# A change to a kernel

A Trainium2 kernel in Tile. Each change is traced through the code before it is run; then its result is given, and at the end why.

## The inputs

From the reference program:

~~~python
D_MODEL = 1024
BATCH = 1
SEQ = 1024
DEPTH = 2
D_MIX = 2 * D_MODEL
W_POOL = D_MIX // 4
W_FFT = D_MIX // 4
W_SSD = D_MIX // 4
W_ATTN = D_MIX - W_POOL - W_FFT - W_SSD
POOL_WINDOWS = (2, 4, 8, 16)
POOL_GC = W_POOL // len(POOL_WINDOWS)
SSD_HEAD_DIM = 64
SSD_HEADS = W_SSD // SSD_HEAD_DIM
SSD_GROUPS = 2
SSD_STATE = 128
CONV_K = 4
CONV_LEFT = 2
CONV_CH = W_SSD + 2 * SSD_GROUPS * SSD_STATE
CHUNK = 128
HEAD_DIM = 64
N_Q_HEADS = W_ATTN // HEAD_DIM
N_KV_HEADS = 2
Q_PER_KV = N_Q_HEADS // N_KV_HEADS
KV_W = N_KV_HEADS * HEAD_DIM
ROPE_AXIS_DIM = HEAD_DIM // 2
ROPE_THETA = 10000.0
GRID_W = 64
BLOCK_Q = CHUNK
N_META = 16
META_PAD = (-N_META) % CHUNK
NORM_EPS = 1e-6
SPLIT_SIZES = (W_POOL, W_POOL, W_FFT, W_FFT, CONV_CH, W_SSD, 2 * SSD_HEADS, W_ATTN, KV_W, KV_W, W_ATTN)
IN_COLS = sum(SPLIT_SIZES)
kernel_name = "hybrid_pool_fourier_ssd_gqa_encoder"
_drawn_inputs = setup_inputs
def setup_inputs(seed: int = 0) -> dict:
    key = jax.random.key(seed)
    ks = jax.random.split(key, 16)
    f32 = jnp.float32
    nrm = lambda k, shape, s: jax.random.normal(k, shape, f32) * s
    x = nrm(ks[0], (BATCH, SEQ, D_MODEL), 1.0)
    meta_tokens = nrm(ks[1], (N_META, D_MODEL), 1.0)
    norm_w = 1.0 + nrm(ks[2], (DEPTH, D_MODEL), 0.02)
    w_in = nrm(ks[3], (DEPTH, D_MODEL, IN_COLS), D_MODEL ** -0.5)
    w_out = nrm(ks[4], (DEPTH, D_MIX, D_MODEL), D_MIX ** -0.5)
    pool_w = nrm(ks[5], (DEPTH, len(POOL_WINDOWS), POOL_GC, POOL_GC), POOL_GC ** -0.5)
    pool_scale = 1.0 + nrm(ks[6], (DEPTH, W_POOL), 0.02)
    fourier_w = nrm(ks[7], (DEPTH, W_FFT, W_FFT), W_FFT ** -0.5)
    conv_w = nrm(ks[8], (DEPTH, CONV_K, CONV_CH), CONV_K ** -0.5)
    conv_b = nrm(ks[9], (DEPTH, CONV_CH), 0.02)
    dt0 = jnp.exp(jax.random.uniform(ks[10], (DEPTH, 2, SSD_HEADS), f32, np.log(1e-3), np.log(1e-1)))
    dt_bias = dt0 + jnp.log(-jnp.expm1(-dt0))
    a_log = jnp.log(jax.random.uniform(ks[11], (DEPTH, 2, SSD_HEADS), f32, 1.0, 16.0))
    d_skip = 1.0 + nrm(ks[12], (DEPTH, SSD_HEADS), 0.1)
    ssd_norm_w = 1.0 + nrm(ks[13], (DEPTH, W_SSD), 0.02)
    q_norm_w = 1.0 + nrm(ks[14], (DEPTH, HEAD_DIM), 0.02)
    k_norm_w = 1.0 + nrm(ks[15], (DEPTH, HEAD_DIM), 0.02)
    return {"x": x, "meta_tokens": meta_tokens, "norm_w": norm_w, "w_in": w_in, "w_out": w_out,
            "pool_w": pool_w, "pool_scale": pool_scale, "fourier_w": fourier_w,
            "conv_w": conv_w, "conv_b": conv_b, "dt_bias": dt_bias, "a_log": a_log,
            "d_skip": d_skip, "ssd_norm_w": ssd_norm_w, "q_norm_w": q_norm_w, "k_norm_w": k_norm_w}
def setup_inputs(seed=0):
    import zlib
    import numpy as np
    out = dict(_drawn_inputs(seed))
    spreads = {}
    factors = {'pool_scale': 8.0, 'conv_b': 2.744, 'ssd_norm_w': 4.53, 'q_norm_w': 8.0, 'k_norm_w': 8.0}
    for name, (base, spread) in spreads.items():
        noise = np.random.default_rng([zlib.crc32(name.encode()), seed]).standard_normal(out[name].shape)
        drawn = base * np.exp(spread * noise) if base else spread * noise
        out[name] = __import__('jax').numpy.asarray(drawn.astype(out[name].dtype))
    for name, factor in factors.items():
        out[name] = (out[name] * factor).astype(out[name].dtype)
    return out
~~~

## The kernel

This version passes the check below. Parts that the changes do not touch are left out, as marked.

~~~python
from contextlib import ExitStack
from itertools import islice
import numpy as np
import concourse.bass as bass
import concourse.tile as tile
from concourse import mybir
from concourse._compat import with_exitstack
F32 = mybir.dt.float32
F32R = mybir.dt.float32r
AF = mybir.ActivationFunctionType
ALU = mybir.AluOpType
AX = mybir.AxisListType
PSUM = bass.MemoryType.PSUM
DRAM = bass.MemoryType.DRAM
D = 1024
SEQ = 1024
NM = 16
L = NM + SEQ
DEPTH = 2
EPS = 1e-6
CH = [(0, 348), (348, 346), (694, 346)]
SLOT = 1056
QC = 104
NQ = L // QC
KT = 9
HALF = L // 2
KCH = [(0, 262), (262, 260)]
WINDOWS = (2, 4, 8, 16)
T_UP, T_GP, T_FA, T_FB, T_GF, T_XBC, T_Z, T_Q, T_K, T_V, T_GA = 0, 4, 8, 10, 12, 16, 24, 28, 32, 33, 34
NT = 38
V_NW, V_PS, V_CW, V_CB, V_SN, V_DS, V_QN, V_KN, V_DTB, V_AL = 0, 8, 12, 44, 52, 56, 60, 61, 62, 63
NV = 64
C_ID, C_BLK, C_MF, C_MB, C_RC, C_RC_END = 0, 128, 256, 360, 464, 464 + 96
NC = C_RC_END
MARKS = []
@with_exitstack
def hybrid_trunk(ctx: ExitStack, tc: tile.TileContext, io, out, depth=DEPTH, taps=None):
    nc = tc.nc
    taps = taps or {}
    def tap(name, ap, idx=None):
        if name in taps:
            nc.sync.dma_start(taps[name] if idx is None else taps[name][idx], ap)
    const = ctx.enter_context(tc.tile_pool(name="const", bufs=1))
    bigp = ctx.enter_context(tc.tile_pool(name="bigp", bufs=1))
    wp = ctx.enter_context(tc.tile_pool(name="wp", bufs=2))
    smp = ctx.enter_context(tc.tile_pool(name="smp", bufs=2))
    psp = ctx.enter_context(tc.tile_pool(name="psp", bufs=2, space=PSUM))
    drp = ctx.enter_context(tc.tile_pool(name="drp", bufs=1, space=DRAM))
    ct = const.tile([128, NC], F32, name="ct")
    nc.sync.dma_start(ct, io["consts"])
    vecs = const.tile([128, DEPTH * NV], F32, name="vecs")
# ... lines 52 to 54 left out
    ones = const.tile([128, 128], F32, name="ones")
    nc.vector.memset(ones, 1.0)
    epst = const.tile([128, 1], F32, name="epst")
    nc.vector.memset(epst, EPS)
    NBIG = 32
    WB = (3, 5)
    PB, LAG = 4, 2
    GK = 2
    FN = (10, 17, 17, 17, 27)
    PC = 8 // GK
    uid = [0]
    def nm(s):
        uid[0] += 1
        return f"{s}{uid[0]}"
    def big(dt=F32):
        return bigp.tile([128, SLOT], dt, name=nm("big"), tag="big", bufs=NBIG)
    SMB = {"n": 6, "q": 5, "s": 3}
    def sm(tag="n", dt=F32):
        return smp.tile([128, 348], dt, name=nm("sm" + tag), tag="sm" + tag, bufs=SMB[tag])
    def chunk_tile(tag, dt=F32):
        return wp.tile([128, 348], dt, name=nm(tag), tag=tag, bufs=PB)
    PSB = {"mm": 2, "sc": 3, "pv": 1, "xx": 2}
    def ps(tag):
        return psp.tile([128, 512], F32, name=nm("ps" + tag), tag=tag, bufs=PSB[tag])
    def f(ap):
        return ap.bitcast(F32)
    def split(hi, lo, src):
        nc.scalar.copy(hi, src)
        nc.vector.tensor_tensor(lo, src, f(hi), op=ALU.subtract)
    def mm3(out_ps, ah, al, bh, bl, start, stop):
        nc.tensor.matmul(out_ps, ah, bh, start=start, stop=False)
        nc.tensor.matmul(out_ps, ah, bl, start=False, stop=False)
        nc.tensor.matmul(out_ps, al, bh, start=False, stop=stop)
    def rstd(ssum, cw, n, tag="n"):
        lt = sm(tag)
        nc.scalar.activation(lt[:, :cw], ssum, AF.Ln, bias=epst, scale=1.0 / n)
        y = sm(tag)
        nc.scalar.activation(y[:, :cw], lt[:, :cw], AF.Exp, scale=-0.5)
        u = sm(tag)
        nc.scalar.activation(u[:, :cw], y[:, :cw], AF.Square)
        nc.vector.scalar_tensor_tensor(u[:, :cw], ssum, n * EPS, u[:, :cw], op0=ALU.add, op1=ALU.mult)
        nc.vector.tensor_scalar(u[:, :cw], u[:, :cw], -0.5 / n, 1.5, op0=ALU.mult, op1=ALU.add)
        nc.vector.tensor_tensor(y[:, :cw], y[:, :cw], u[:, :cw], op=ALU.mult)
        return y
    class S:
        pass
    def vec(l, col, n=1):
        return vecs[:, l * NV + col:l * NV + col + n]
    def prenorm(l, h):
        hh = [big(F32R) for _ in range(8)]
        hl = [big(F32R) for _ in range(8)]
        for c0, cw in CH:
            acc = [sm(), sm()]
            for d in range(4):
                for i, eng in ((0, nc.gpsimd), (1, nc.vector)):
                    sq = acc[i] if d == 0 else sm()
                    nc.scalar.activation(sq[:, :cw], h[4 * i + d][:, c0:c0 + cw], AF.Square)
                    if d:
                        eng.tensor_tensor(acc[i][:, :cw], acc[i][:, :cw], sq[:, :cw], op=ALU.add)
            ss = ps("xx")
            for i in range(2):
                nc.tensor.matmul(ss[:, :cw], ones, acc[i][:, :cw], start=(i == 0), stop=(i == 1))
            rs = rstd(ss[:, :cw], cw, D)
            for d in range(8):
                t = sm()
                nc.vector.scalar_tensor_tensor(t[:, :cw], h[d][:, c0:c0 + cw], vec(l, V_NW + d), rs[:, :cw], op0=ALU.mult, op1=ALU.mult)
                split(hh[d][:, c0:c0 + cw], hl[d][:, c0:c0 + cw], t[:, :cw])
        return hh, hl
    def wsplit(raws, cols=128):
        r = []
        for raw in raws:
            wh = wp.tile([128, 4, 128], F32R, name=nm("wh"), tag="wh", bufs=WB[1])
            wl = wp.tile([128, 4, 128], F32R, name=nm("wl"), tag="wl", bufs=WB[1])
            split(wh[:, :, :cols], wl[:, :, :cols], raw)
            r += [(wh[:, k, :cols], wl[:, k, :cols]) for k in range(4)]
        return r
    def wraw(src, cols=128):
        w = wp.tile([128, 4, 128], F32, name=nm("wr"), tag="wr", bufs=WB[0])
        nc.sync.dma_start(w[:, :, :cols], src)
        return w[:, :, :cols]
    def proj(s, w, evac, cols=128):
        for ci, (c0, cw) in enumerate(CH):
            p = ps("mm")
            for k in range(8):
                mm3(p[:cols, :cw], *w[k], s.hh[k][:, c0:c0 + cw], s.hl[k][:, c0:c0 + cw], k == 0, k == 7)
                if k % GK == GK - 1 and k < 7:
                    yield
            evac(ci, c0, cw, p[:cols, :cw])
            yield
    def win(l, t):
        return wsplit([wraw(io["w1"][l, t, :, 4 * i:4 * i + 4]) for i in range(2)])
    def proj_copy(s, w, off=0):
        t = big()
        yield from proj(s, w, lambda ci, c0, cw, p: nc.scalar.copy(t[:, off + c0:off + c0 + cw], p))
        return t
    def keep_raw(s, key, i, w, n, cols=128):
        if key not in s.gd:
            s.gd[key] = drp.tile([n, cols, L], F32, name=nm("gd"))
        def evac(ci, c0, cw, p):
            t = sm("s")
            nc.scalar.copy(t[:cols, :cw], p)
            nc.sync.dma_start(s.gd[key][i, :, c0:c0 + cw], t[:cols, :cw])
        yield from proj(s, w, evac, cols)
    def spill(l, s, t0, n, key):
        for i in range(n):
            yield from keep_raw(s, key, i, win(l, t0 + i), n)
    def spill_dt(l, s):
        yield from keep_raw(s, "dt", 0, wsplit([wraw(io["wdt"][l, :, k:k + 4], 40) for k in (0, 4)], 40), 1, 40)
    def spill_fft(l, s):
        for i in range(2):
            c = 1 - i
            for kind in range(2):
                raws = []
                for k in (0, 4):
                    a = wraw(io["w1"][l, T_FA + i, :, k:k + 4])
                    b = wraw(io["w1"][l, T_FB + i, :, k:k + 4])
                    r = (a, b)[kind]
                    nc.vector.tensor_tensor(r[:, :, c:], a[:, :, c:], b[:, :, c:], op=(ALU.add, ALU.subtract)[kind])
                    raws += wsplit([r])
                yield from keep_raw(s, "fft", 2 * i + kind, raws, 4)
    def silu_(tiles):
        for t in tiles:
            nc.scalar.activation(t[:, :L], t[:, :L], AF.Silu)
        tc.keep_in_program_order(nc.scalar.preload_act_table_set("natural_log_exp_and_others"))
        return tiles
    def gates(src, n0, n):
        g = [big() for _ in range(n)]
        for i in range(n):
            nc.sync.dma_start(g[i][:, :L], src[n0 + i])
        return silu_(g)
    def outproj(l, g, mixed, src, dst, keep=None):
        mh = [big(F32R) for _ in range(4)]
        ml = [big(F32R) for _ in range(4)]
        for c0, cw in CH:
            for k in range(4):
                if keep is None:
                    m = chunk_tile("pf")[:, :cw]
                    nc.sync.dma_start(m, mixed[k, :, c0:c0 + cw])
                else:
                    m = mixed[k][:, c0:c0 + cw]
                split(mh[k][:, c0:c0 + cw], ml[k][:, c0:c0 + cw], m)
        for d in range(8):
            rows = slice(d * 128, d * 128 + 128)
            w = wsplit([wraw(io["w2"][l, g, d])])
            if keep is not None and src is not None:
                nc.sync.dma_start(keep[d][:, :L], src[rows])
            for c0, cw in CH:
                if keep is None:
                    ht = chunk_tile("ph")[:, :cw]
                    nc.sync.dma_start(ht, src[rows, c0:c0 + cw])
                else:
                    ht = keep[d][:, c0:c0 + cw]
                p = ps("mm")
                for k in range(4):
                    mm3(p[:, :cw], *w[k], mh[k][:, c0:c0 + cw], ml[k][:, c0:c0 + cw], k == 0, k == 3)
                nc.vector.tensor_tensor(ht, ht, p[:, :cw], op=ALU.add)
                if dst is not None and keep is None:
                    nc.sync.dma_start(dst[rows, c0:c0 + cw], ht)
                yield
            if dst is not None and keep is not None:
                skip = L - dst.shape[1]
                nc.sync.dma_start(dst[rows], keep[d][:, skip:L])
    def pool_group(l, s, g):
        w = WINDOWS[g]
        u = big()
        nc.vector.memset(u[:, 0:8], 0.0)
        nc.vector.memset(u[:, 8 + L:16 + L], 0.0)
        nc.sync.dma_start(u[:, 8:8 + L], s.gd["u"][g])
        yield
        if g % 2 == 0:
            s.gp = gates(s.gd["p"], g, 2)
            yield
        gt = s.gp[g % 2]
        pw = sm()[:, :128]
        nc.sync.dma_start(pw, io["pool_w"][l, g])
        pws = sm(dt=F32R)
        pwh, pwl = pws[:, :128], pws[:, 128:256]
        split(pwh, pwl, pw)
        cur, m = u, 1
        while m < w:
            nxt = big()
            if m == 1:
                a, b = 1, 0
                lo, n = 1, L + 15
            else:
                a, b = m // 2, -(m // 2)
                lo, n = m, L + 16 - 2 * m
            nc.gpsimd.tensor_tensor(nxt[:, lo:lo + n], cur[:, lo - (1 if m == 1 else m // 2):lo - (1 if m == 1 else m // 2) + n], cur[:, lo + (0 if m == 1 else m // 2):lo + (0 if m == 1 else m // 2) + n], op=ALU.add)
            cur, m = nxt, 2 * m
        rc = ct[:, C_RC + 24 * g:C_RC + 24 * g + 24]
        e0, e1 = w // 2, w // 2 - 1
        nc.vector.tensor_tensor(cur[:, 8:8 + e0], cur[:, 8:8 + e0], rc[:, 0:e0], op=ALU.mult)
        if e1:
            nc.vector.tensor_tensor(cur[:, 8 + L - e1:8 + L], cur[:, 8 + L - e1:8 + L], rc[:, 12:12 + e1], op=ALU.mult)
        for c0, cw in CH:
            d = sm()
            nc.vector.scalar_tensor_tensor(d[:, :cw], cur[:, 8 + c0:8 + c0 + cw], 1.0 / w, u[:, 8 + c0:8 + c0 + cw], op0=ALU.mult, op1=ALU.subtract)
            dh, dl = sm(dt=F32R), sm(dt=F32R)
            split(dh[:, :cw], dl[:, :cw], d[:, :cw])
            p = ps("xx")
            mm3(p[:, :cw], pwh, pwl, dh[:, :cw], dl[:, :cw], True, True)
            o = sm("s")
            nc.vector.scalar_tensor_tensor(o[:, :cw], p[:, :cw], vec(l, V_PS + g), gt[:, c0:c0 + cw], op0=ALU.mult, op1=ALU.mult)
            nc.sync.dma_start(s.md["p"][g, :, c0:c0 + cw], o[:, :cw])
            yield
    def fft_tables(l, s):
        cc = big()
        nc.sync.dma_start(cc[:, :1026], io["cc"])
        t = [big() for _ in range(4)]
        cN = t[2][0:1, 512:512 + 257]
        nc.sync.dma_start(cN, io["cn"])
        a = [t[i][:, 0:512] for i in range(4)]
        nc.vector.memset(t[2][0:1, 0:512], 0.0)
        wn = t[3][0:1, 512:1024]
        nc.sync.dma_start(a[0], io["fw"][l, 0])
        nc.sync.dma_start(a[1], io["fw"][l, 1])
        nc.sync.dma_start(t[2][1:128, 0:512], io["fw"][l, 2, 1:128])
        nc.sync.dma_start(a[3], io["fw"][l, 3])
        nc.sync.dma_start(wn, io["fw"][l, 2, 0:1])
        we = [t[0][:, 512:1024], t[1][:, 512:1024]]
        wo = [a[2], a[3]]
        for i in range(2):
            nc.vector.tensor_tensor(we[i], a[i], a[2 + i], op=ALU.add)
            nc.vector.tensor_tensor(wo[i], a[i], a[2 + i], op=ALU.subtract)
        s.m1, s.m2 = [], []
        for c in range(2):
            p = ps("xx")
            for m in range(2):
                nc.tensor.matmul(p, cc[:, m * 257 + c * 128:m * 257 + c * 128 + 128], we[m], start=(m == 0), stop=False)
            nc.tensor.matmul(p, cN[:, c * 128:c * 128 + 128], wn, start=False, stop=True)
            o = big(F32R)
            split(o[:, 0:512], o[:, 512:1024], p)
            s.m1.append(o)
        for c in range(2):
            p = ps("xx")
            for m in range(2):
                nc.tensor.matmul(p, cc[:, 514 + m * 256 + c * 128:514 + m * 256 + c * 128 + 128], wo[m], start=(m == 0), stop=(m == 1))
            o = big(F32R)
            split(o[:, 0:512], o[:, 512:1024], p)
            s.m2.append(o)
        p = ps("xx")
        for m in range(2):
            nc.tensor.matmul(p[0:1, :], cc[:, m * 257 + 256:m * 257 + 257], we[m], start=(m == 0), stop=False)
        nc.tensor.matmul(p[0:1, :], cN[:, 256:257], wn, start=False, stop=True)
        s.mn = big(F32R)[0:1, :1024]
        split(s.mn[:, 0:512], s.mn[:, 512:1024], p[0:1, :])
        yield
    def fft_fold(l, s):
        s.fe, s.fo = [], []
        for i in range(2):
            for kind in range(2):
                u = big()
                nc.sync.dma_start(u[:, :L], s.gd["fft"][2 * i + kind])
                fo = big()
                if kind == 0:
                    nc.vector.tensor_copy(fo[:, 0:HALF + 1], u[:, 0:HALF + 1])
                    nc.vector.tensor_tensor(fo[:, 1:HALF], u[:, 1:HALF], u[:, HALF + 1:L][:, ::-1], op=ALU.add)
                else:
                    nc.vector.memset(fo[:, 0:1], 0.0)
                    nc.vector.tensor_tensor(fo[:, 1:HALF], u[:, 1:HALF], u[:, HALF + 1:L][:, ::-1], op=ALU.subtract)
                    if i == 0:
                        y = big()[0:1, 0:HALF + 1]
                        nc.vector.tensor_copy(y, u[0:1, 0:HALF + 1])
                        nc.vector.tensor_tensor(y[:, 1:HALF], u[0:1, 1:HALF], u[0:1, HALF + 1:L][:, ::-1], op=ALU.add)
                        ny = big(F32R)
                        s.nyh, s.nyl = ny[0:1, 0:HALF + 1], ny[0:1, 528:528 + HALF + 1]
                        split(s.nyh, s.nyl, y)
                n = HALF + 1 - kind
                r = big(F32R)
                split(r[:, 0:n], r[:, 528:528 + n], fo[:, 0:n])
                (s.fe, s.fo)[kind].append(r)
                yield
    def fft_inner(l, s):
        s.uc, s.us = [], []
        for n in range(5):
            n0 = n * 128
            for kind in range(2):
                nn = min(128, HALF + 1 - kind - n0)
                src, m = ((s.fe, s.m1), (s.fo, s.m2))[kind]
                p = ps("xx")
                for c in range(2):
                    mm3(p[:nn], src[c][:, n0:n0 + nn], src[c][:, 528 + n0:528 + n0 + nn], m[c][:, 0:512], m[c][:, 512:1024], c == 0, c == 1 and kind == 1)
                if kind == 0:
                    mm3(p[:nn], s.nyh[:, n0:n0 + nn], s.nyl[:, n0:n0 + nn], s.mn[:, 0:512], s.mn[:, 512:1024], False, True)
                o = big(F32R)
                split(o[:nn, 0:512], o[:nn, 512:1024], p[:nn])
                (s.uc, s.us)[kind].append(o)
            yield
    def fft_outer(l, s):
        y = [big() for _ in range(4)]
        for ki, (k0, kw) in enumerate(KCH):
            tab = []
            for n in range(5):
                t = big(F32R)
                nc.gpsimd.dma_start(t[:, :1048], io["dl"][ki, n])
                tab.append(t)
            for d in range(4):
                pa, pb = ps("xx"), ps("xx")
                for kind, p in ((0, pa), (1, pb)):
                    u = (s.uc, s.us)[kind]
                    for n in range(5):
                        nn = min(128, HALF + 1 - kind - n * 128)
                        mm3(p[:, :kw], u[n][:nn, d * 128:d * 128 + 128], u[n][:nn, 512 + d * 128:512 + d * 128 + 128],
                            tab[n][:nn, 524 * kind:524 * kind + kw], tab[n][:nn, 524 * kind + 262:524 * kind + 262 + kw], n == 0, n == 4)
                a = sm()
                nc.scalar.copy(a[:, :kw], pa[:, :kw])
                w = min(kw, HALF + 1 - k0)
                nc.vector.tensor_tensor(y[d][:, k0:k0 + w], a[:, :w], pb[:, :w], op=ALU.subtract)
                r0 = 1 if k0 == 0 else 0
                r1 = min(kw, HALF - k0)
                nc.vector.tensor_tensor(y[d][:, L - k0 - r1 + 1:L - k0 - r0 + 1][:, ::-1], a[:, r0:r1], pb[:, r0:r1], op=ALU.add)
                yield
        s.fy = y
    def fft_mix(l, s):
        s.md["f"] = drp.tile([4, 128, L], F32, name=nm("md"))
        g = gates(s.gd["f"], 0, 4)
        for d in range(4):
            nc.vector.tensor_tensor(s.fy[d][:, :L], s.fy[d][:, :L], g[d][:, :L], op=ALU.mult)
            nc.sync.dma_start(s.md["f"][d], s.fy[d][:, :L])
            yield
    def qk_chunk(l, s, wcol, c0, cw, p):
        raw = sm("q")
        nc.scalar.copy(raw[:, :cw], p)
        sq = sm("q")
        nc.scalar.activation(sq[:, :cw], raw[:, :cw], AF.Square)
        ss = ps("xx")
        nc.tensor.matmul(ss[:, :cw], blk, sq[:, :cw], start=True, stop=True)
        rs = rstd(ss[:, :cw], cw, 64, "q")
        nc.vector.scalar_tensor_tensor(raw[:, :cw], raw[:, :cw], vec(l, wcol), rs[:, :cw], op0=ALU.mult, op1=ALU.mult)
        sw = sm("q")
        nc.vector.stream_shuffle(sw[:, :cw], raw[:, :cw], [i ^ 1 for i in range(32)])
        cos, sin = sm(), sm()
        nc.sync.dma_start(cos[:, :cw], io["cosT"][:, c0:c0 + cw])
        nc.sync.dma_start(sin[:, :cw], io["sinT"][:, c0:c0 + cw])
        nc.gpsimd.tensor_tensor(raw[:, :cw], raw[:, :cw], cos[:, :cw], op=ALU.mult)
        nc.vector.tensor_tensor(sw[:, :cw], sw[:, :cw], sin[:, :cw], op=ALU.mult)
        nc.vector.tensor_tensor(raw[:, :cw], raw[:, :cw], sw[:, :cw], op=ALU.add)
        return raw
    def att_kv(l, s):
        s.k1 = [big(F32R) for _ in range(2)]
        s.k3 = [big(F32R) for _ in range(2)]
        for v in range(2):
            nc.vector.memset(f(s.k3[v])[64:65, :L], 1.0)
        def evac(ci, c0, cw, p):
            r = qk_chunk(l, s, V_KN, c0, cw, p)
            cs = slice(c0, c0 + cw)
            for v in range(2):
                src = r[64 * v:64 * v + 64, :cw]
                nc.scalar.copy(s.k1[v][0:64, cs], src)
                nc.scalar.copy(s.k1[v][64:128, cs], src)
                nc.vector.tensor_tensor(s.k3[v][0:64, cs], src, f(s.k1[v])[64 * v:64 * v + 64, cs], op=ALU.subtract)
        yield from proj(s, win(l, T_K), evac)
        yield
        vt = yield from proj_copy(s, win(l, T_V))
        s.vt = [big(F32R)[:, :1024].rearrange("p (k v c) -> p k v c", v=2, c=128) for _ in range(2)]
        s.vt.append(wp.tile([128, 1, 2, 128], F32R, name=nm("vt"), tag="vt", bufs=1))
        for k0 in range(0, KT, 4):
            kn = min(4, KT - k0)
            rows = 128 if k0 < 8 else L - 1024
            p = ps("xx")
            for k in range(kn):
                nc.tensor.transpose(p[:rows, k * 128:k * 128 + 128], vt[:, (k0 + k) * 128:(k0 + k) * 128 + rows], ident)
            pv = p[:rows, :kn * 128].rearrange("p (k v c) -> p k v c", v=2, c=64)
            for v in range(2):
                hi = s.vt[k0 // 4][:rows, 0:kn, v, 0:64]
                lo = s.vt[k0 // 4][:rows, 0:kn, v, 64:128]
                split(hi, lo, pv[:, :, v])
        yield
    def att_q(l, s, t):
        s1 = [big(F32R) for _ in range(2)]
        def evac(ci, c0, cw, p):
            r = qk_chunk(l, s, V_QN, c0, cw, p)
            cs = slice(c0, c0 + cw)
            for e in range(2):
                src = r[64 * e:64 * e + 64, :cw]
                hi = s1[e][64 * e:64 * e + 64, cs]
                nc.scalar.copy(hi, src)
                nc.vector.tensor_tensor(s1[e][64 - 64 * e:128 - 64 * e, cs], src, f(hi), op=ALU.subtract)
        yield from proj(s, win(l, T_Q + t), evac)
        s.s1[t] = s1
        yield
    def att_max(l, s, t):
        s1, k1 = s.s1[t], s.k1[t // 2]
        mx = wp.tile([128, KT, 2, 3], F32, name=nm("mx"), tag="mx", bufs=2)
        nc.vector.memset(mx[:, KT - 1], 0.0)
        s.q2[t] = [big(F32R) for _ in range(2)]
        for e in range(2):
            nc.gpsimd.dma_start(s.q2[t][e][0:64, :L], s1[e][64 * e:64 * e + 64, :L])
        for e in range(2):
            for q in range(KT):
                qn = min(128, L - q * 128)
                for ci, (c0, cw) in enumerate(CH):
                    p = ps("sc")
                    nc.tensor.matmul(p[:qn, :cw], s1[e][:, q * 128:q * 128 + qn], k1[:, c0:c0 + cw], start=True, stop=True)
                    nc.vector.tensor_reduce(mx[:qn, q, e, ci:ci + 1], p[:qn, :cw], axis=AX.X, op=ALU.max)
                yield
        mneg = wp.tile([128, KT, 33], F32, name=nm("mneg"), tag="mneg", bufs=2)
        nc.vector.memset(mneg, 0.0)
        for e in range(2):
            nc.vector.tensor_reduce(mneg[:, :, 32 * e], mx[:, :, e], axis=AX.X, op=ALU.max, negate=True)
        for q0 in range(0, KT, 4):
            p = ps("xx")
            n = 0
            for q in range(q0, min(q0 + 4, KT)):
                qn = min(128, L - q * 128)
                nc.tensor.transpose(p[:33, n:n + qn], mneg[:qn, q, :], ident[:qn, :qn])
                n += qn
            for e in range(2):
                nc.scalar.copy(s.q2[t][e][64:65, q0 * 128:q0 * 128 + n], p[32 * e:32 * e + 1, :n])
        yield
    def att_main(l, s, t):
# ... lines 466 to 470 left out
        def score(i):
# ... lines 472 to 477 left out
            nc.tensor.matmul(p[:kn, :cw], k3[0:65, kr], q2[e][0:65, cs], start=False, stop=True)
            pf, ph, pl = chunk_tile("pf"), chunk_tile("ph", F32R), chunk_tile("pl", F32R)
            nc.scalar.activation(pf[:kn, :cw], p[:kn, :cw], AF.Exp, scale=0.125)
            nc.scalar.copy(ph[:kn, :cw], pf[:kn, :cw])
            nc.vector.tensor_tensor(pl[:kn, :cw], pf[:kn, :cw], f(ph)[:kn, :cw], op=ALU.subtract)
            if k == 0:
                hold["first"] = pf
                hold["acc", e] = wp.tile([128, 348], F32, name=nm("acc"), tag="acc", bufs=2)
            else:
                acc = hold["acc", e]
                a = hold["first"] if k == 1 else acc
                nc.gpsimd.tensor_tensor(acc[:kn, :cw], a[:kn, :cw], pf[:kn, :cw], op=ALU.add)
            ring[i] = (ph, pl)
        def weigh(i):
            c0, cw, e, k = work[i]
# ... lines 493 to 497 left out
            pv = hold["pv"]
            ph, pl = ring.pop(i)
            nc.tensor.matmul(pv[:, :cw], s.vt[k // 4][:kn, k % 4, v, :], ph[:kn, :cw], start=(k == 0), stop=False)
            nc.tensor.matmul(pv[:, :cw], s.vt[k // 4][:kn, k % 4, v, :], pl[:kn, :cw], start=False, stop=(k == KT - 1))
            if k < KT - 1:
                return
# ... lines 504 to 506 left out
            nc.tensor.matmul(sums[r, :cw], ones[:, :64], hold["acc", e][:, :cw], start=True, stop=True)
            top = sm()
            nc.scalar.copy(top[r, :cw], pv[0:64, :cw])
            nc.vector.tensor_tensor(o[r, cs], top[r, :cw], pv[64:128, :cw], op=ALU.add)
            if e == 1:
                ri, rn = sm(), sm()
                nc.scalar.activation(ri[:, :cw], sums[:, :cw], AF.Ln)
                nc.scalar.activation(ri[:, :cw], ri[:, :cw], AF.Exp, scale=-1.0)
                nc.vector.tensor_tensor(rn[:, :cw], ri[:, :cw], sums[:, :cw], op=ALU.mult)
                nc.vector.scalar_tensor_tensor(ri[:, :cw], rn[:, :cw], 2.0, ri[:, :cw], op0=ALU.subtract, op1=ALU.mult)
                nc.vector.scalar_tensor_tensor(o[:, cs], ri[:, :cw], -1.0, o[:, cs], op0=ALU.mult, op1=ALU.mult)
        for i in range(len(work) + LAG):
            if i < len(work):
                score(i)
            if i >= LAG:
                weigh(i - LAG)
            yield
        g, = silu_([(yield from proj_copy(s, win(l, T_GA + t)))])
        nc.vector.tensor_tensor(o[:, :L], o[:, :L], g[:, :L], op=ALU.mult)
        nc.sync.dma_start(s.md["a"][t], o[:, :L])
        yield
    def ssd_dt(l, s):
        x, e, u, dt, t1 = [big() for _ in range(5)]
        R = slice(0, 40)
        nc.sync.dma_start(x[R, :L], s.gd["dt"][0])
        nc.vector.tensor_scalar(x[R, :L], x[R, :L], vec(l, V_DTB)[:40], None, op0=ALU.add)
        nc.scalar.activation(e[R, :L], x[R, :L], AF.Abs)
        nc.scalar.activation(e[R, :L], e[R, :L], AF.Exp, scale=-1.0)
        nc.vector.tensor_scalar(u[R, :L], e[R, :L], 1.0, None, op0=ALU.add)
        nc.vector.scalar_tensor_tensor(e[R, :L], u[R, :L], 1.0, e[R, :L], op0=ALU.subtract, op1=ALU.subtract)
        nc.scalar.activation(u[R, :L], u[R, :L], AF.Ln)
        nc.vector.tensor_tensor(u[R, :L], u[R, :L], e[R, :L], op=ALU.subtract)
        nc.vector.scalar_tensor_tensor(dt[R, :L], x[R, :L], 0.0, u[R, :L], op0=ALU.max, op1=ALU.add)
        a = wp.tile([40, 1], F32, name=nm("a"), tag="a", bufs=1)
        nc.scalar.activation(a, vec(l, V_AL)[R], AF.Exp)
        nc.vector.tensor_scalar(a, a, -1.0, None, op0=ALU.mult)
        da = x
        nc.vector.tensor_scalar(da[R, :L], dt[R, :L], a, None, op0=ALU.mult)
        scm = u
        nc.vector.memset(scm[:40, :L], 1.0)
        nc.vector.memset(scm[:40, :L].rearrange("p (q t) -> p q t", t=QC)[:, :, 0:1], 0.0)
        nc.vector.memset(t1[32:64, :L], 0.0)
        nc.vector.tensor_tensor_scan(t1[0:32, :L], scm[0:32, :L], da[0:32, :L], 0.0, op0=ALU.mult, op1=ALU.add)
        nc.vector.tensor_tensor_scan(t1[32:40, :L][:, ::-1], scm[32:40, :L], da[32:40, :L][:, ::-1], 0.0, op0=ALU.mult, op1=ALU.add)
        cs = t1[R, :L].rearrange("p (q t) -> p q t", t=QC)
        ce = wp.tile([40, NQ], F32, name=nm("ce"), tag="ce", bufs=1)
        nc.vector.tensor_copy(ce[0:32], cs[0:32, :, QC - 1])
        nc.vector.tensor_copy(ce[32:40], cs[32:40, :, 0])
        e3 = e[R, :L].rearrange("p (q t) -> p q t", t=QC)
        nc.vector.tensor_tensor(e3, ce.unsqueeze(2).broadcast_to([40, NQ, QC]), cs, op=ALU.subtract)
        nc.scalar.activation(e[R, :L], e[R, :L], AF.Exp)
        nc.vector.tensor_tensor(t1[64:104, :L], e[R, :L], dt[R, :L], op=ALU.mult)
        ecs = u
        nc.scalar.activation(ecs[R, :L], t1[R, :L], AF.Exp)
        dec = wp.tile([40, NQ], F32, name=nm("dec"), tag="dec", bufs=1)
        nc.scalar.activation(dec, ce, AF.Exp)
        csd = drp.tile([NQ, 2, 8, QC], F32, name=nm("csd"))
        ecd = drp.tile([NQ, 2, 8, QC], F32, name=nm("ecd"))
        ded = drp.tile([2, 8, NQ], F32, name=nm("ded"))
# ... lines 566 to 570 left out
        s.decb = wp.tile([128, 2, 8, NQ], F32, name=nm("decb"), tag="decb", bufs=1)
# ... lines 572 to 589 left out
    def ssd_conv(l, s, t):
        x = big()
        nc.vector.memset(x[:, 0:2], 0.0)
        nc.vector.memset(x[:, 2 + L:4 + L], 0.0)
        yield from proj(s, win(l, T_XBC + t), lambda ci, c0, cw, p: nc.scalar.copy(x[:, 2 + c0:2 + c0 + cw], p))
        y = big()
        nc.scalar.activation(y[:, :L], x[:, 0:L], AF.Identity, bias=vec(l, V_CB + t), scale=vec(l, V_CW + t))
        for j in range(1, 4):
            nc.vector.scalar_tensor_tensor(y[:, :L], x[:, j:j + L], vec(l, V_CW + 8 * j + t), y[:, :L], op0=ALU.mult, op1=ALU.add)
        nc.sync.dma_start(s.md["x"][t], y[:, :L])
        yield
    def ssd_tok(s, q):
        qs = slice(q * QC, (q + 1) * QC)
        px = ps("sc")
        for j in range(4):
            nc.tensor.transpose(px[:QC, j * 128:j * 128 + 128], s.xbc[j][:, qs], ident)
        pb = ps("xx")
        for g in range(2):
            nc.tensor.transpose(pb[:QC, g * 128:g * 128 + 128], s.xbc[4 + g][:, qs], ident)
        bt = sm("q")[:QC, :256]
        nc.scalar.copy(bt, pb[:QC, :256])
        return px, bt
    def hv(ap):
        return ap.rearrange("p (j a c) -> p j a c", a=2, c=64)
# ... lines 614 to 628 left out
    def ssd_off(s, q, st, tag):
        qs = slice(q * QC, (q + 1) * QC)
        p = ps(tag)
        for j in range(4):
            nc.tensor.matmul(p[:, j * QC:(j + 1) * QC], st[:, j * 128:j * 128 + 128], s.xbc[6 + j // 2][:, qs], start=True, stop=True)
        return p[:, :4 * QC]
    def ssd_bwd(l, s):
        s.sb = {}
        s.xbc = gates(s.md["x"], 0, 8)
        st = None
        for q in range(NQ - 1, 0, -1):
            px, bt = ssd_tok(s, q)
            xw = big()[:QC, :512]
            if q % 2:
                t = big()
            st = ssd_state(s, 1, q, px, bt, st, xw, t[:, 512 * (q % 2):512 * (q % 2) + 512])
            s.sb[q - 1] = st
            yield
    def ssd_fwd(l, s):
        s.y = [s.xbc[j] for j in range(4)]
        mf, mb = ct[:QC, C_MF:C_MF + QC], ct[:QC, C_MB:C_MB + QC]
# ... lines 650 to 708 left out
        for q in range(NQ + 1):
# ... lines 710 to 712 left out
            if q:
                st = finish(q - 1, st)
                yield
    def ssd_z(l, s):
        s.z = gates(s.gd["z"], 0, 4)
        yield
    def ssd_fin(l, s):
        for c0, cw in CH:
            cs = slice(c0, c0 + cw)
            ss = ps("xx")
            for j in range(4):
                nc.vector.tensor_tensor(s.y[j][:, cs], s.y[j][:, cs], s.z[j][:, cs], op=ALU.mult)
                sq = sm()
                nc.scalar.activation(sq[:, :cw], s.y[j][:, cs], AF.Square)
                nc.tensor.matmul(ss[:, :cw], ones, sq[:, :cw], start=(j == 0), stop=(j == 3))
            rs = rstd(ss[:, :cw], cw, 512)
            for j in range(4):
                nc.vector.scalar_tensor_tensor(s.y[j][:, cs], s.y[j][:, cs], vec(l, V_SN + j), rs[:, :cw], op0=ALU.mult, op1=ALU.mult)
            yield
    def run(*gens, mark=None):
        if MARKS is not None and mark:
            MARKS.append((mark, len(nc.cur_bb.bb.instructions)))
        for g in gens:
            for _ in g:
                pass
    def weave(*streams):
        st = [[iter(g), n, 0] for g, n in streams]
        while st:
            x = min(st, key=lambda x: (x[2] + 0.5) / x[1])
            x[2] += 1
            if next(x[0], StopIteration) is StopIteration:
                st.remove(x)
            else:
                yield
    def chain(*gens):
        for g in gens:
            yield from g
    nc.scalar.preload_act_table_set("natural_log_exp_and_others")
    h = [big() for _ in range(8)]
    for c0, cw in CH:
        for d in range(8):
            nc.sync.dma_start(h[d][:, c0:c0 + cw], io["xT"][d * 128:(d + 1) * 128, c0:c0 + cw])
    hsrc = io["xT"]
    for l in range(depth):
        s = S()
        s.md, s.s1, s.q2, s.xbc, s.z, s.gd = {}, {}, {}, {}, [], {}
        s.hh, s.hl = prenorm(l, h)
        for d in range(8):
            tap(f"hn{l}", f(s.hh[d])[:, :L], d)
        fill = chain(spill(l, s, T_UP, 4, "u"), spill(l, s, T_GP, 4, "p"), spill_dt(l, s), spill_fft(l, s), spill(l, s, T_GF, 4, "f"), spill(l, s, T_Z, 4, "z"),
                     *[ssd_conv(l, s, t) for t in range(8)])
        for g in "apx":
            s.md[g] = drp.tile([8 if g == "x" else 4, 128, L], F32, name=nm("md"))
        run(weave((chain(att_kv(l, s), att_q(l, s, 0), att_max(l, s, 0)), 9 * PC + 19), (islice(fill, FN[0] * PC), FN[0] * PC)), mark="kvq")
        for t in range(4):
            if t < 3:
                side = [att_q(l, s, t + 1), att_max(l, s, t + 1)]
            else:
                side = [pool_group(l, s, g) for g in range(4)]
            n = FN[t + 1] * PC
            run(weave((att_main(l, s, t), 57 + 3 * PC), (chain(*side), 20 + 3 * PC), (islice(fill, n) if t < 3 else fill, n)), mark=f"att{t}")
        d0, d1, d2 = [drp.tile([D, L], F32, name=nm("hd")) for _ in range(3)]
        run(weave((outproj(l, 3, s.md["a"], hsrc, d0), 24), (chain(ssd_dt(l, s), fft_fold(l, s), fft_tables(l, s), fft_inner(l, s), fft_outer(l, s), fft_mix(l, s)), 23)), mark="out att, fft")
        run(weave((ssd_bwd(l, s), 9), (outproj(l, 0, s.md["p"], d0, d1), 24)), mark="bwd, out pool")
        run(weave((ssd_fwd(l, s), 20), (chain(outproj(l, 1, s.md["f"], d1, d2), ssd_z(l, s)), 25)), mark="fwd, out fft")
        h = [big() for _ in range(8)]
        for d in range(8):
            nc.sync.dma_start(h[d][:, :L], d2[d * 128:(d + 1) * 128])
        run(ssd_fin(l, s), mark="fin")
        for t in range(4):
            tap(f"mix{l}", s.y[t][:, :L], 8 + t)
        if l < depth - 1:
            hsrc = drp.tile([D, L], F32, name=nm("hd"))
            run(outproj(l, 2, s.y, None, hsrc, h), mark="out ssd")
        else:
            run(outproj(l, 2, s.y, None, out, h), mark="out ssd")
def _rnd12(x):
    b = np.ascontiguousarray(x, np.float32).view(np.uint32).astype(np.uint64)
    b = (b + 0x7FF + ((b >> 12) & 1)) & 0xFFFFF000
    return b.astype(np.uint32).view(np.float32)
def _constants():
# ... lines 794 to 797 left out
    i = np.arange(QC)
    c[:QC, C_MF:C_MF + QC] = i[None, :] >= i[:, None]
    c[:QC, C_MB:C_MB + QC] = i[None, :] <= i[:, None]
    for g, w in enumerate(WINDOWS):
        for t in range(w // 2):
# ... lines 803 to 807 left out
    m = np.arange(257)
    ang = 2 * np.pi / 512 * ((m[:, None] * m[None, :]) % 512)
    cm, sn = np.cos(ang) * sc, np.sin(ang) * sc
    cn = np.ascontiguousarray(cm[256:257], f32)
    cc = np.concatenate([cm[:128], cm[128:256], sn[:128, :256], sn[128:256, :256]], 1).astype(f32)
    n = np.arange(640)
    k = np.arange(522)
    ang = 2 * np.pi / L * ((n[:, None] * k[None, :]) % L)
    dl = np.zeros((2, 5, 128, 1048), f32)
    for kind, tab in ((0, np.cos(ang)), (1, np.sin(ang))):
        tab = np.where(n[:, None] <= HALF, tab, 0.0)
        hi = _rnd12(tab)
        lo = _rnd12(tab - hi)
        for ki, (k0, kw) in enumerate(KCH):
            for p, part in ((0, hi), (1, lo)):
                o = 524 * kind + 262 * p
                dl[ki, :, :, o:o + kw] = part[:, k0:k0 + kw].reshape(5, 128, kw)
    rows = np.repeat(np.arange(16, dtype=f32), 64)
    cols = np.tile(np.arange(64, dtype=f32), 16)
    z = np.zeros(NM, f32)
    rows, cols = np.concatenate([z, rows]), np.concatenate([z, cols])
    freqs = (f32(10000.0) ** (-np.arange(0, 32, 2, dtype=f32) / f32(32))).astype(f32)
    ang = np.concatenate([rows[:, None] * freqs, cols[:, None] * freqs], 1).astype(f32).astype(np.float64)
# ... lines 831 to 833 left out
    cosT = np.ascontiguousarray(np.tile(cosT, (2, 1)), f32)
    sinT = np.ascontiguousarray(np.tile(sinT, (2, 1)), f32)
    return {"consts": c, "cc": cc, "cn": cn, "dl": dl, "cosT": cosT, "sinT": sinT}
def _layout(i):
# ... lines 838 to 854 left out
    rows = np.concatenate([np.arange(256), [256], np.arange(511, 384, -1), np.arange(384, 256, -1)])
# ... lines 856 to 858 left out
    for l in range(DEPTH):
        col = lambda x: x.reshape(-1, 128).T
        v += [col(a["norm_w"][l]), col(a["pool_scale"][l]), col(a["conv_w"][l].reshape(-1)), col(a["conv_b"][l]),
              col(a["ssd_norm_w"][l]), col(np.repeat(a["d_skip"][l], 64)), col(np.tile(a["q_norm_w"][l], 2)), col(np.tile(a["k_norm_w"][l], 2)),
# ... lines 863 to 867 left out
def kernel(**inputs):
    import concourse.bacc as _bacc
    from concourse.bass_utils import run_bass_kernel_spmd as _run
    arrays = _layout(inputs)
    nc = _bacc.Bacc("TRN2", target_bir_lowering=False, num_devices=1)
    io = {k: nc.dram_tensor(k, v.shape, mybir.dt.from_np(v.dtype), kind="ExternalInput").ap() for k, v in arrays.items()}
    out = nc.dram_tensor("out", (D, SEQ), F32, kind="ExternalOutput").ap()
    with tile.TileContext(nc) as tc:
        hybrid_trunk(tc, io, out)
    r = _run(nc, [arrays], core_ids=[0])
    return np.ascontiguousarray(r.results[0]["out"].T)[None]
~~~

## The check

Each version is built for the chip and then run in the instruction-level simulator with its race detector on. The run must end, and the outputs must be finite and agree with the reference within bounds. A version can fail by a data race, a semaphore race, a deadlock, NaN or inf, wrong values, a read of memory that it has not written, or a refusal by the build. The simulator fills memory that was never written with NaN and refuses most reads of bytes that still belong to an earlier tile. Tile gives a tile its slot at its first write; tiles of one tag take their slots in the order in which the code first writes them, while other ready work may be reordered; a deadlock over slots is found when the kernel is built.

## Change 1, to the kernel above

~~~diff
--- before.py
+++ after.py
@@ -117,8 +117,10 @@
             rs = rstd(ss[:, :cw], cw, D)
             for d in range(8):
                 t = sm()
+                hi, lo = hh[d][:, c0:c0 + cw], hl[d][:, c0:c0 + cw]
                 nc.vector.scalar_tensor_tensor(t[:, :cw], h[d][:, c0:c0 + cw], vec(l, V_NW + d), rs[:, :cw], op0=ALU.mult, op1=ALU.mult)
-                split(hh[d][:, c0:c0 + cw], hl[d][:, c0:c0 + cw], t[:, :cw])
+                nc.scalar.copy(hi, t[:, :cw])
+                (nc.vector if d % 2 else nc.gpsimd).tensor_tensor(lo, t[:, :cw], f(hi), op=ALU.subtract)
         return hh, hl
     def wsplit(raws, cols=128):
         r = []
@@ -182,33 +184,40 @@
         for i in range(n):
             nc.sync.dma_start(g[i][:, :L], src[n0 + i])
         return silu_(g)
+    def keep_mixed(s, key, t, o):
+        hi, lo = big(F32R), big(F32R)
+        split(hi[:, :L], lo[:, :L], o)
+        for i, x in ((0, hi), (1, lo)):
+            nc.gpsimd.dma_start(s.md[key][t, i], x[:, :L])
     def outproj(l, g, mixed, src, dst, keep=None):
         mh = [big(F32R) for _ in range(4)]
         ml = [big(F32R) for _ in range(4)]
-        for c0, cw in CH:
+        if keep is None:
             for k in range(4):
-                if keep is None:
-                    m = chunk_tile("pf")[:, :cw]
-                    nc.sync.dma_start(m, mixed[k, :, c0:c0 + cw])
-                else:
-                    m = mixed[k][:, c0:c0 + cw]
-                split(mh[k][:, c0:c0 + cw], ml[k][:, c0:c0 + cw], m)
+                nc.gpsimd.dma_start(mh[k][:, :L], mixed[k, 0])
+                nc.gpsimd.dma_start(ml[k][:, :L], mixed[k, 1])
+        else:
+            for c0, cw in CH:
+                for k in range(4):
+                    split(mh[k][:, c0:c0 + cw], ml[k][:, c0:c0 + cw], mixed[k][:, c0:c0 + cw])
         for d in range(8):
             rows = slice(d * 128, d * 128 + 128)
             w = wsplit([wraw(io["w2"][l, g, d])])
-            if keep is not None and src is not None:
-                nc.sync.dma_start(keep[d][:, :L], src[rows])
             for c0, cw in CH:
-                if keep is None:
-                    ht = chunk_tile("ph")[:, :cw]
-                    nc.sync.dma_start(ht, src[rows, c0:c0 + cw])
+                if keep is not None:
+                    ht = keep[d][:, c0:c0 + cw]
                 else:
-                    ht = keep[d][:, c0:c0 + cw]
+                    ht = chunk_tile("pf")[:, :cw]
+                    if src is not None:
+                        nc.sync.dma_start(ht, src[rows, c0:c0 + cw])
                 p = ps("mm")
                 for k in range(4):
                     mm3(p[:, :cw], *w[k], mh[k][:, c0:c0 + cw], ml[k][:, c0:c0 + cw], k == 0, k == 3)
-                nc.vector.tensor_tensor(ht, ht, p[:, :cw], op=ALU.add)
-                if dst is not None and keep is None:
+                if keep is None and src is None:
+                    nc.scalar.copy(ht, p[:, :cw])
+                else:
+                    nc.vector.tensor_tensor(ht, ht, p[:, :cw], op=ALU.add)
+                if keep is None:
                     nc.sync.dma_start(dst[rows, c0:c0 + cw], ht)
                 yield
             if dst is not None and keep is not None:
@@ -239,7 +248,7 @@
             else:
                 a, b = m // 2, -(m // 2)
                 lo, n = m, L + 16 - 2 * m
-            nc.gpsimd.tensor_tensor(nxt[:, lo:lo + n], cur[:, lo - (1 if m == 1 else m // 2):lo - (1 if m == 1 else m // 2) + n], cur[:, lo + (0 if m == 1 else m // 2):lo + (0 if m == 1 else m // 2) + n], op=ALU.add)
+            nc.vector.tensor_tensor(nxt[:, lo:lo + n], cur[:, lo - (1 if m == 1 else m // 2):lo - (1 if m == 1 else m // 2) + n], cur[:, lo + (0 if m == 1 else m // 2):lo + (0 if m == 1 else m // 2) + n], op=ALU.add)
             cur, m = nxt, 2 * m
         rc = ct[:, C_RC + 24 * g:C_RC + 24 * g + 24]
         e0, e1 = w // 2, w // 2 - 1
@@ -253,10 +262,10 @@
             split(dh[:, :cw], dl[:, :cw], d[:, :cw])
             p = ps("xx")
             mm3(p[:, :cw], pwh, pwl, dh[:, :cw], dl[:, :cw], True, True)
-            o = sm("s")
-            nc.vector.scalar_tensor_tensor(o[:, :cw], p[:, :cw], vec(l, V_PS + g), gt[:, c0:c0 + cw], op0=ALU.mult, op1=ALU.mult)
-            nc.sync.dma_start(s.md["p"][g, :, c0:c0 + cw], o[:, :cw])
+            nc.vector.scalar_tensor_tensor(cur[:, 8 + c0:8 + c0 + cw], p[:, :cw], vec(l, V_PS + g), gt[:, c0:c0 + cw], op0=ALU.mult, op1=ALU.mult)
             yield
+        keep_mixed(s, "p", g, cur[:, 8:8 + L])
+        yield
     def fft_tables(l, s):
         cc = big()
         nc.sync.dma_start(cc[:, :1026], io["cc"])
@@ -366,11 +375,10 @@
                 yield
         s.fy = y
     def fft_mix(l, s):
-        s.md["f"] = drp.tile([4, 128, L], F32, name=nm("md"))
         g = gates(s.gd["f"], 0, 4)
         for d in range(4):
             nc.vector.tensor_tensor(s.fy[d][:, :L], s.fy[d][:, :L], g[d][:, :L], op=ALU.mult)
-            nc.sync.dma_start(s.md["f"][d], s.fy[d][:, :L])
+            keep_mixed(s, "f", d, s.fy[d][:, :L])
             yield
     def qk_chunk(l, s, wcol, c0, cw, p):
         raw = sm("q")
@@ -403,9 +411,11 @@
                 nc.scalar.copy(s.k1[v][0:64, cs], src)
                 nc.scalar.copy(s.k1[v][64:128, cs], src)
                 nc.vector.tensor_tensor(s.k3[v][0:64, cs], src, f(s.k1[v])[64 * v:64 * v + 64, cs], op=ALU.subtract)
-        yield from proj(s, win(l, T_K), evac)
-        yield
-        vt = yield from proj_copy(s, win(l, T_V))
+        vt = big()
+        streams = [proj(s, win(l, T_K), evac), proj(s, win(l, T_V), lambda ci, c0, cw, p: nc.scalar.copy(vt[:, c0:c0 + cw], p))]
+        for _ in CH:
+            for g in streams:
+                yield from islice(g, PC)
         s.vt = [big(F32R)[:, :1024].rearrange("p (k v c) -> p k v c", v=2, c=128) for _ in range(2)]
         s.vt.append(wp.tile([128, 1, 2, 128], F32R, name=nm("vt"), tag="vt", bufs=1))
         for k0 in range(0, KT, 4):
@@ -523,7 +533,7 @@
             yield
         g, = silu_([(yield from proj_copy(s, win(l, T_GA + t)))])
         nc.vector.tensor_tensor(o[:, :L], o[:, :L], g[:, :L], op=ALU.mult)
-        nc.sync.dma_start(s.md["a"][t], o[:, :L])
+        keep_mixed(s, "a", t, o[:, :L])
         yield
     def ssd_dt(l, s):
         x, e, u, dt, t1 = [big() for _ in range(5)]
@@ -761,9 +771,10 @@
             tap(f"hn{l}", f(s.hh[d])[:, :L], d)
         fill = chain(spill(l, s, T_UP, 4, "u"), spill(l, s, T_GP, 4, "p"), spill_dt(l, s), spill_fft(l, s), spill(l, s, T_GF, 4, "f"), spill(l, s, T_Z, 4, "z"),
                      *[ssd_conv(l, s, t) for t in range(8)])
-        for g in "apx":
-            s.md[g] = drp.tile([8 if g == "x" else 4, 128, L], F32, name=nm("md"))
-        run(weave((chain(att_kv(l, s), att_q(l, s, 0), att_max(l, s, 0)), 9 * PC + 19), (islice(fill, FN[0] * PC), FN[0] * PC)), mark="kvq")
+        for g in "apf":
+            s.md[g] = drp.tile([4, 2, 128, L], F32R, name=nm("md"))
+        s.md["x"] = drp.tile([8, 128, L], F32, name=nm("md"))
+        run(weave((chain(att_kv(l, s), att_q(l, s, 0), att_max(l, s, 0)), 9 * PC + 18), (islice(fill, FN[0] * PC), FN[0] * PC)), mark="kvq")
         for t in range(4):
             if t < 3:
                 side = [att_q(l, s, t + 1), att_max(l, s, t + 1)]
@@ -773,11 +784,14 @@
             run(weave((att_main(l, s, t), 57 + 3 * PC), (chain(*side), 20 + 3 * PC), (islice(fill, n) if t < 3 else fill, n)), mark=f"att{t}")
         d0, d1, d2 = [drp.tile([D, L], F32, name=nm("hd")) for _ in range(3)]
         run(weave((outproj(l, 3, s.md["a"], hsrc, d0), 24), (chain(ssd_dt(l, s), fft_fold(l, s), fft_tables(l, s), fft_inner(l, s), fft_outer(l, s), fft_mix(l, s)), 23)), mark="out att, fft")
-        run(weave((ssd_bwd(l, s), 9), (outproj(l, 0, s.md["p"], d0, d1), 24)), mark="bwd, out pool")
-        run(weave((ssd_fwd(l, s), 20), (chain(outproj(l, 1, s.md["f"], d1, d2), ssd_z(l, s)), 25)), mark="fwd, out fft")
+        run(weave((ssd_bwd(l, s), 9), (outproj(l, 0, s.md["p"], None, d1), 24)), mark="bwd, out pool")
+        run(weave((ssd_fwd(l, s), 20), (chain(outproj(l, 1, s.md["f"], d0, d2), ssd_z(l, s)), 25)), mark="fwd, out fft")
         h = [big() for _ in range(8)]
         for d in range(8):
             nc.sync.dma_start(h[d][:, :L], d2[d * 128:(d + 1) * 128])
+            t = big()
+            nc.sync.dma_start(t[:, :L], d1[d * 128:(d + 1) * 128])
+            nc.gpsimd.tensor_tensor(h[d][:, :L], h[d][:, :L], t[:, :L], op=ALU.add)
         run(ssd_fin(l, s), mark="fin")
         for t in range(4):
             tap(f"mix{l}", s.y[t][:, :L], 8 + t)
~~~

### Trace

1. Hunks in order.
 - `prenorm`: the split is written out. `lo` alternates between `nc.gpsimd` (even d) and `nc.vector` (odd d). Tags "smn" and "big".
 - `keep_mixed` is new: two F32R "big" tiles, a split, and two gpsimd DMAs to `s.md[key][t, i]`.
 - `outproj`: with `keep is None` the halves are loaded from DRAM into `mh`/`ml`. `ht` moves from tag "ph" to "pf". A new case `src is None` copies instead of adding.
 - `pool_group`: the window adds move to vector, the result is written into `cur`, and `keep_mixed` with one more yield follows.
 - `fft_mix`: `s.md["f"]` is no longer made here, and `keep_mixed` replaces the DMA.
 - `att_kv`: the K and V projections are interleaved chunk by chunk. Tags "wh", "wl", "wr", "mm", "big".
 - `att_main` tail: `keep_mixed`.
 - Layer body: `md` tiles become `[4, 2, 128, L]` F32R for a, p and f, "x" keeps its shape, and the weave weight goes from 19 to 18.
 - Tail: pool outproj writes d1 alone, FFT outproj reads d0 and writes d2, and `h` is d2 plus d1 through one more "big".

2. Prenorm. Is the gpsimd operand legal? `t` and `f(hi)` are SBUF tiles and `lo` is an SBUF F32R tile. The Trainium skill, PSUM page, bars GpSimd only from PSUM, and no PSUM operand occurs here. `hi` is written by `nc.scalar.copy(hi, t[:, :cw])`, and Tile orders that before the read. Closed.

3. `keep_mixed` and its readers. `nc.gpsimd.dma_start(s.md[key][t, i], x[:, :L])` writes a `[128, L]` F32R block. `outproj` reads `mixed[k, 0]` and `mixed[k, 1]` with the same shape and type. The DMA page of the Trainium skill says a float32r destination always casts and that a cast needs SWDGE, and these DMAs are issued from gpsimd. The names agree: "a" is written for t 0 to 3, "p" for g 0 to 3, "f" for d 0 to 3, each before its outproj in program order. All eight blocks are covered. Closed.

4. The sums. d0 is `hsrc` plus attention, d1 is the pool product (`nc.scalar.copy(ht, p[:, :cw])`), and d2 is d0 plus FFT. `h[d]` is loaded from d2 and `t` from d1, then added. Together these give the residual plus three mixers. The last call, `outproj(l, 2, s.y, None, ..., h)`, has `keep` set, so it takes the `else` and adds the fourth. The arithmetic holds.

5. Pool group. Does writing `cur` destroy values still needed? Chunk c0 is read into `d` by the first instruction of the chunk, and the write covers the same columns 8+c0 to 8+c0+cw. Later chunks read other columns. `keep_mixed` reads 8 to 8+L, all written by the three chunks. At that point `u` is dead and so is this group's gate `gt`, so `cur`, at most one gate, `hi` and `lo` make at most four, below the earlier peak of `u`, two gates, `cur` and `nxt`. No growth in the peak.

6. `att_kv`, the weights. The new line is `streams = [proj(s, win(l, T_K), evac), proj(s, win(l, T_V), ...)]`. `proj` is a generator, but its arguments are evaluated when the list is built, and `win` is an ordinary function. Both calls to `win` therefore run before the first yield.
 Each `win` passes two raws to `wsplit`, which makes one `wh` and one `wl` per raw, with `bufs=WB[1]`; `WB = (3, 5)`, so there are 5 slots per tag. K takes wh 1 and 2, V takes wh 3 and 4. The old code created V's pair only after K's last chunk.

7. How long do they live? `for _ in CH: for g in streams: yield from islice(g, PC)` with PC = 8 // 2 = 4. One chunk yields after k = 1, 3, 5 and once after `evac`, which is 4, so the order is K0, V0, K1, V1, K2, V2. Every chunk reads all of `w[0]` to `w[7]`. Tiles 1 and 2 are thus last read in K2, and 3 and 4 in V2.

8. The other stream. The weave has weights 9*4+18 = 54 and `FN[0] * PC` = 40. Keys: 0.5/54 = 0.0093 for kv and 0.5/40 = 0.0125 for fill, so kv goes first and pauses after K0's k = 1. Next 1.5/54 = 0.0278 exceeds 0.0125, so fill starts. Its first act is `keep_raw(s, key, i, win(l, t0 + i), n)`, which makes wh 5 and wh 6.
 Live tiles at that point: K 2, V 2, fill 2, six against five slots. Question: can wh 6 get a slot from anything that does not itself wait on wh 6?

9. Candidates for that slot. wh 1 and 2 are free after K2, wh 3 and 4 after V2, wh 5 after fill's own third chunk. Fill's chunks read `w[4]` to `w[7]`, which are the halves in wh 6, so wh 5 is out. Only K2 or V2 can release one. Blocked work may be overtaken by ready work, so K could still run ahead; whether it can depends on PSUM.

10. PSUM tag "mm" has 2 slots (`PSB = {"mm": 2, ...}`), shared by K, V and fill through `p = ps("mm")`. Order of first writes, by key:
 - p1 = K0 at 0.0093
 - p2 = fill chunk 0 at 0.0125
 - p3 = V0 at 4.5/54 = 0.0833
 - p4 = fill chunk 1 at 4.5/40 = 0.1125
 - p5 = K1 at 8.5/54 = 0.157

 p1 completes and is evacuated by `qk_chunk`'s copy. p2 receives k = 0 to 3 from wh 5 and then stops, since k = 4 needs wh 6; it keeps its slot. p3 takes p1's slot, completes, and is evacuated by the copy into `vt`. p4 is next in the tag. Its k = 0 matmul has its operands, so it may take p3's slot, and then it too stops at k = 4. Now p2 and p4 hold both slots.
 p5 cannot be written. If p4 were instead never started, p5 still may not be first written before p4. Either way K1 does not start, so K2 and V2 do not either.

11. The cycle: wh 6 waits for K2 or V2, these come behind p5, p5 waits for p2 or p4, and both need wh 6. No slot lies outside it. The same holds for `wl`, which is allocated in pairs with `wh`. It arises in the first weave of layer 0 on every order that the slot rule permits.
 In the old order K and fill gave 2 + 2 = 4 live, and V's pair came after K's last chunk, so 5 slots sufficed. The change to `9 * PC + 18` only matches the dropped yield.

12. Remaining places. "wr" has 3 slots, and each raw is consumed by `wsplit` right away, with two at a time in `win`, so it is no problem. `vt = big()` in `att_kv` brings "big" to about 16 + 4 + 1 + 2 = 23 of 32 there. In the attention tail `g` is dead after the product, while `o`, `hi` and `lo` remain and `s1`/`q2` of that t have been read out, so 32 is enough. In the tail, 8 `h` and one `t` join four `s.y` and four `s.z`. The "pf" tag gets a third use but holds one tile per chunk. The unseen parts of `score` and `ssd_fwd` do not bear on the first weave.

13. Weighing. The data path (steps 3 to 5) reads consistently. The slot count in steps 8 to 11 is met first and does not depend on timing. The forecast is that the build finds the waiting cycle over "wh" and "mm".

Verdict before the run: it deadlocks (chance of passing: 5 in 100).

### Result

The version deadlocked.

~~~text
DeadlockException: Deadlock detected!
Tile mx919_3840 (needed by I-3841, InstMemset from kernel.py::449) is waiting for a slot of tag 'mx' of pool 'wp' (bufs=2); all of that tag's slots are held by mx217_1051, mx486_2103.
Tile mneg1138_4740 (needed by I-4741, InstMemset from kernel.py::462) is waiting for a slot of tag 'mneg' of pool 'wp' (bufs=2); all of that tag's slots are held by mneg285_1308, mneg703_2997.
Tile a4671_20426 (needed by I-20427, InstActivation from kernel.py::551) is waiting for a slot of tag 'a' of pool 'wp' (bufs=1); all of that tag's slots are held by a2022_8438.
Tile wh111_377 (needed by I-379, InstTensorCopy from kernel.py::82) is waiting for a slot of tag 'wh' of pool 'wp' (bufs=5); all of that tag's slots are held by wh102_354, wh104_358, wh109_373, wh96_342, wh98_346.
Tile wr169_793 (needed by I-794, InstDMACopy from kernel.py::135) is waiting for a slot of tag 'wr' of pool 'wp' (bufs=3); all of that tag's slots are held by wr108_371, wr142_630, wr143_632.
Tile smn196_939 (needed by I-941, InstDMACopy from kernel.py::395) is waiting for a slot of tag 'smn' of pool 'smp' (bufs=6); all of that tag's slots are held by smn137_563, smn138_564, smn156_691, smn157_692, smn185_864, smn186_865.
Tile psmm127_498 (needed by I-499, InstMatmult from kernel.py::85) is waiting for a slot of tag 'mm' of pool 'psp' (bufs=2); all of that tag's slots are held by psmm114_382, psmm126_472.
If the tiles on a line above must be live at the same time, raise bufs= for their tag or give some of them another tag.
  line 889, in kernel: with tile.TileContext(nc) as tc:
~~~

## Trying a fix

Steps 6 to 11 found it. In the message wh96 and wh98 are K's, wh102 and wh104 V's, wh109 is fill's, and wh111 is step 8's sixth. psmm114 and psmm126 are fill's chunks 0 and 1, and psmm127 is K1, step 10's p5.

~~~diff
--- before.py
+++ after.py
@@ -123,9 +123,13 @@
                 (nc.vector if d % 2 else nc.gpsimd).tensor_tensor(lo, t[:, :cw], f(hi), op=ALU.subtract)
         return hh, hl
-    def wsplit(raws, cols=128):
+    def wsplit(raws, cols=128, dst=None):
         r = []
-        for raw in raws:
-            wh = wp.tile([128, 4, 128], F32R, name=nm("wh"), tag="wh", bufs=WB[1])
-            wl = wp.tile([128, 4, 128], F32R, name=nm("wl"), tag="wl", bufs=WB[1])
+        for i, raw in enumerate(raws):
+            if dst is None:
+                wh = wp.tile([128, 4, 128], F32R, name=nm("wh"), tag="wh", bufs=WB[1])
+                wl = wp.tile([128, 4, 128], F32R, name=nm("wl"), tag="wl", bufs=WB[1])
+            else:
+                wh = dst[i][:, 0:512].rearrange("p (k c) -> p k c", c=128)
+                wl = dst[i][:, 512:1024].rearrange("p (k c) -> p k c", c=128)
             split(wh[:, :, :cols], wl[:, :, :cols], raw)
             r += [(wh[:, k, :cols], wl[:, k, :cols]) for k in range(4)]
@@ -144,6 +148,6 @@
             evac(ci, c0, cw, p[:cols, :cw])
             yield
-    def win(l, t):
-        return wsplit([wraw(io["w1"][l, t, :, 4 * i:4 * i + 4]) for i in range(2)])
+    def win(l, t, dst=None):
+        return wsplit([wraw(io["w1"][l, t, :, 4 * i:4 * i + 4]) for i in range(2)], dst=dst)
     def proj_copy(s, w, off=0):
         t = big()
@@ -413,5 +417,6 @@
                 nc.vector.tensor_tensor(s.k3[v][0:64, cs], src, f(s.k1[v])[64 * v:64 * v + 64, cs], op=ALU.subtract)
         vt = big()
-        streams = [proj(s, win(l, T_K), evac), proj(s, win(l, T_V), lambda ci, c0, cw, p: nc.scalar.copy(vt[:, c0:c0 + cw], p))]
+        wv = [big(F32R) for _ in range(2)]
+        streams = [proj(s, win(l, T_K), evac), proj(s, win(l, T_V, wv), lambda ci, c0, cw, p: nc.scalar.copy(vt[:, c0:c0 + cw], p))]
         for _ in CH:
             for g in streams:
~~~

V's split weights move to two "big" tiles, so K and fill hold at most four of the five "wh" and "wl" slots, and K and V stay interleaved. "big" then holds about 16 + 4 + 1 + 2 = 23 of 32 there, with no added SBUF. Raising WB[1] would cost 4096 bytes per partition, where little is left. The remaining risk is a later fault that the deadlock hid, likely around the attention tail or the new F32R DRAM tiles. Chance of passing: 86 in 100.

The patched version passed the check.

The run confirms that with V's split weights in two "big" tiles the build finds a slot order and the outputs stay within bounds; the patched version was not run on a chip. The patch cures the fault and keeps K and V interleaved with fill beside them. What it spends is two "big" slots until V's last chunk. No run tested a larger `WB[1]`, so the shortage of space forecast for it is unproven.

## Why change 1 failed

The deciding rule is the statement about Tile under "The check": tiles of one tag are first written in code order, and each gets its slot at that write. A waiting tile therefore needs a release by work that does not itself stand behind it, in this tag or another.

Before change 1, `win(l, T_V)` was called only after K's last chunk, so K or V held one pair and fill the other.

On a chip. The build stops while the instructions are being ordered, so no program exists and nothing reaches a chip.

The trace in hindsight. Steps 6 to 11 decided it, and they hold. The keys recompute: 0.0833, 0.1125 and 0.157.

Step 12 is false in "The "pf" tag gets a third use": the diff drops the `m` tile of `outproj` from "pf" and moves `ht` there, so beside `score` it still has two uses. Its "wr" line, "so it is no problem", holds for the cause only: `wr108` stays held because the split into `wh111` cannot start. The message's lines on "mx", "mneg", "a", "wr" and "smn" are likely consequences, since none remains in the patched version.

No second fault showed. The patched version keeps the lines of steps 2 to 5, and its pass bears out that data path.

To carry over. When two generators that allocate from one tag are built together and interleaved, count the tiles each holds until its last use, add those of any woven stream, and compare with the tag's `bufs`. A count above `bufs` deadlocks only if no release can come first, so check whether a blocked stream also holds slots of any tag, in SBUF or PSUM, that the releasing stream needs next, or has an earlier first write in that tag.
